# A change to a kernel

A Trainium2 kernel in raw Bass. Each change is traced through the code before it is run; then its result is given, and at the end why.

## The inputs

From the reference program:

~~~python
D_MODEL = 1024
BATCH = 1
SEQ = 512
DEPTH = 1
CHUNK = 64
N_MEM = 256
EPS = 1e-6
A_HEADS = 16
A_KV_HEADS = 2
A_HEAD_DIM = 64
A_GROUP = A_HEADS // A_KV_HEADS
WINDOW = 128
WIN_CHUNKS = WINDOW // CHUNK
KEY_SPAN = WIN_CHUNKS * CHUNK
REL_BUCKETS = 32
REL_MAX_DIST = WINDOW
X_HEADS = 4
X_HEAD_DIM = 128
POOL_WINDOWS = (2, 4, 8, 16)
POOL_GROUPS = len(POOL_WINDOWS)
POOL_GROUP_DIM = 128
POOL_WIDTH = POOL_GROUPS * POOL_GROUP_DIM
N_BRANCH = 3
D_FF = -(-8 * D_MODEL // 768) * 256
A_Q = A_HEADS * A_HEAD_DIM
A_KV = A_KV_HEADS * A_HEAD_DIM
X_Q = X_HEADS * X_HEAD_DIM
IN_COLS = A_Q + 2 * A_KV + X_Q + POOL_WIDTH + N_BRANCH * D_MODEL
kernel_name = "hybrid_swa_sink_pool_memxattn_block"
_drawn_inputs = setup_inputs
def setup_inputs(seed: int = 0) -> dict:
    key = jax.random.key(seed)
    ks = jax.random.split(key, 24)
    f32 = jnp.float32
    def nrm(k, shape, fan_in):
        return jax.random.normal(k, shape, f32) * (fan_in ** -0.5)
    def gain(k, shape):
        return jnp.ones(shape, f32) + 0.02 * jax.random.normal(k, shape, f32)
    L = DEPTH
    return {
        "x": jax.random.normal(ks[0], (BATCH, SEQ, D_MODEL), f32),
        "mem": jax.random.normal(ks[1], (BATCH, N_MEM, D_MODEL), f32),
        "norm_mix_pre": gain(ks[2], (L, D_MODEL)),
        "norm_mix_post": gain(ks[3], (L, D_MODEL)),
        "norm_mem": gain(ks[4], (L, D_MODEL)),
        "w_in": nrm(ks[5], (L, D_MODEL, IN_COLS), D_MODEL),
        "rel_bias": 0.1 * jax.random.normal(ks[6], (REL_BUCKETS, A_HEADS), f32),
        "attn_sinks": 0.5 * jax.random.normal(ks[7], (L, A_HEADS), f32),
        "w_mem_kv": nrm(ks[8], (L, D_MODEL, 2 * X_Q), D_MODEL),
        "w_pool_map": nrm(ks[9], (L, POOL_GROUPS, POOL_GROUP_DIM, POOL_GROUP_DIM), POOL_GROUP_DIM),
        "pool_scale": gain(ks[10], (L, POOL_WIDTH)),
        "w_branch_a": nrm(ks[11], (L, A_Q, D_MODEL), A_Q),
        "w_branch_x": nrm(ks[12], (L, X_Q, D_MODEL), X_Q),
        "w_branch_p": nrm(ks[13], (L, POOL_WIDTH, D_MODEL), POOL_WIDTH),
        "w_out": nrm(ks[14], (L, D_MODEL, D_MODEL), D_MODEL),
        "norm_ffn_pre": gain(ks[15], (L, D_MODEL)),
        "norm_ffn_post": gain(ks[16], (L, D_MODEL)),
        "w_ffn_gate": nrm(ks[17], (L, D_MODEL, D_FF), D_MODEL),
        "w_ffn_up": nrm(ks[18], (L, D_MODEL, D_FF), D_MODEL),
        "w_ffn_down": nrm(ks[19], (L, D_FF, D_MODEL), D_FF),
    }
def setup_inputs(seed=0):
    import zlib
    import numpy as np
    out = dict(_drawn_inputs(seed))
    spreads = {}
    factors = {'norm_mix_pre': 3.073,
     'norm_mix_post': 3.653,
     'norm_mem': 8.0,
     'rel_bias': 14.997,
     'attn_sinks': 64.0,
     'pool_scale': 9.841,
     'norm_ffn_pre': 3.447,
     'norm_ffn_post': 51.976}
    for name, (base, spread) in spreads.items():
        noise = np.random.default_rng([zlib.crc32(name.encode()), seed]).standard_normal(out[name].shape)
        drawn = base * np.exp(spread * noise) if base else spread * noise
        out[name] = __import__('jax').numpy.asarray(drawn.astype(out[name].dtype))
    for name, factor in factors.items():
        out[name] = (out[name] * factor).astype(out[name].dtype)
    return out
~~~

## The kernel

This version passes the check below. Parts that the changes do not touch are left out, as marked.

~~~python
import math
from contextlib import ExitStack
import numpy as np
import concourse.bass as bass
from concourse import mybir
F32 = mybir.dt.float32
F32R = mybir.dt.float32r
BF16 = mybir.dt.bfloat16
ALU = mybir.AluOpType
ACT = mybir.ActivationFunctionType
AX_X = mybir.AxisListType.X
P = 128
SEQ, D, N_MEM = 512, 1024, 256
TT, MT, KT = SEQ // P, N_MEM // P, D // P
CHUNK = 64
NC_ = SEQ // CHUNK
A_HEADS, HD, GROUPS = 16, 64, 2
KEYS = 2 * CHUNK
X_HEADS = 4
# ... lines 20 to 23 left out
EPS = 1e-6
# ... lines 25 to 30 left out
PIN_COL = QX_COL + X_HEADS * P
GATE_COL = PIN_COL + 4 * P
A_UNITS = GROUPS * NC_
X_UNITS = X_HEADS * 2
# ... lines 35 to 42 stand in the diff
    nb, n = REL_BUCKETS // 2, np.abs(rel)
    exact = nb // 2
    large = exact + (np.log(np.maximum(n, 1) / exact) / np.log(KEYS / exact) * (nb - exact)).astype(np.int32)
    ids = (rel > 0) * nb + np.where(n < exact, n, np.minimum(large, nb - 1))
# ... lines 47 to 53 stand in the diff
    steps += [[("pin", g)] for g in range(4)]
    def gates(jp):
        return [[("gate", 6 * jp + 2 * b + i)] for b in range(3) for i in range(2)]
    def merge(jp):
        a = [[("a", 2 * jp)], [("a", 2 * jp + 1)]]
# ... lines 59 to 64 stand in the diff
    n = len(steps)
    stream = [("step", s) for s in range(n)]
    for c, at in ((1, n - 2), (0, n - 6)):
        stream[at:at] = [("out", 2 * c), ("out", 2 * c + 1)]
    stream += [("out", k) for k in range(4, KT)]
# ... lines 70 to 76 stand in the diff
    NS = len(steps)
    tiles = [t for s in steps for t in s]
    tile_no = {t: n for n, t in enumerate(tiles)}
    step_end = np.cumsum([len(s) for s in steps]).tolist()
    at_stream = {g: n for n, g in enumerate(stream)}
    UNIT0 = steps.index([("q", 5)])
# ... lines 83 to 89 stand in the diff
    def row_bcast(v, n=D):
        return ap(v, 0, [[0, P], [1, n]])
    BASE = 16512
    def sb(name, kb, shape, dt=F32):
        return nc.alloc_sbuf_tensor_at(name, shape, dt, offset=BASE + int(kb * KB))
    raw = [sb(f"raw{i}", 8 * i, [P, 2, 1024]) for i in range(2)]
# ... lines 96 to 98 left out
    hT_hi, hT_lo = sb("hT_hi", 40, [P, KT, SEQ], F32R), sb("hT_lo", 56, [P, KT, SEQ], F32R)
    memT_hi, memT_lo = sb("memT_hi", 72, [P, KT, N_MEM], F32R), sb("memT_lo", 80, [P, KT, N_MEM], F32R)
    gates = sb("gates", 72, [P, 12, SEQ])
    k_dup = sb("k_dup", 96, [P, GROUPS, CHUNK + SEQ])
    v_c = sb("v_c", 100.5, [P, NC_, P])
    bias = sb("bias", 104.5, [P, GROUPS, 4, KEYS])
    mv = sb("mv", 108.5, [P, MT, X_HEADS, P])
    probs = [sb(f"probs{i}", 112.5 + 2 * i, [P, 4, P]) for i in range(2)]
    probsT = sb("probsT", 116.5, [P, 4, P])
    pooled = [sb(f"pooled{i}", 118.5 + 2.0625 * i, [P, PAD + SEQ]) for i in range(4)]
    vT = sb("vT", 118.5, [P, CHUNK + SEQ])
# ... lines 110 to 118 stand in the diff
    op_hi, op_lo = sb("op_hi", 176, [P, 4, SEQ], F32R), sb("op_lo", 184, [P, 4, SEQ], F32R)
    mvT = sb("mvT", 176, [P, X_HEADS, N_MEM])
# ... lines 121 to 124 left out
    mk = sb("mk", 200, [P, X_HEADS, N_MEM])
# ... lines 126 to 140 left out
    wd_hi = [sb(f"wd_hi{k}", a, [P, D], F32R) for k, a in enumerate(down_at)]
    wd_lo = [sb(f"wd_lo{k}", a + 4, [P, D], F32R) for k, a in enumerate(down_at)]
# ... lines 143 to 149 stand in the diff
        small_at[0] += 32 * math.ceil(4 * int(np.prod(shape[1:])) / 32) / KB
        return t
    sink = small("sink", [P, GROUPS, 4])
# ... lines 153 to 158 stand in the diff
    row_max = [small(f"row_max{i}", [P, 4]) for i in range(2)]
    neg_max = [small(f"neg_max{i}", [P, 4]) for i in range(2)]
    sink_gap = [small(f"sink_gap{i}", [P, 4]) for i in range(2)]
    row_sum = [small(f"row_sum{i}", [P, 4]) for i in range(2)]
    denom = [small(f"denom{i}", [P, 4]) for i in range(2)]
# ... lines 164 to 170 stand in the diff
        pair = [ctx.enter_context(nc.psum_tensor(f"pair{i}", [P, 2, SEQ], F32)) for i in range(4)]
        def bk(i):
            return pair[i // 2][:, i % 2, :]
        def row_bank(t, h):
            return bk(2 * PAIR_OF[t] + h)
        scores = pair[2]
# ... lines 177 to 183 stand in the diff
        rel_loaded, rel_built, rel_saved, bias_loaded = (sem(n) for n in ("rel_loaded", "rel_built", "rel_saved", "bias_loaded"))
        smalls_loaded = sem("smalls_loaded")
# ... lines 186 to 192 stand in the diff
        scores_full, scores_read, neg_max_ready, exps_done = (sem(n) for n in ("scores_full", "scores_read", "neg_max_ready", "exps_done"))
        probs_ready, probs_turned, probsT_ready = (sem(n) for n in ("probs_ready", "probs_turned", "probsT_ready"))
        o_full, o_hi_done, o_split = sem("o_full"), sem("o_hi_done"), sem("o_split")
        pool_diff_ready, map_hi_done = sem("pool_diff_ready"), sem("map_hi_done")
        sigmoid_ready, mixed_ready, mrg_hi_done, mrg_split = (sem(n) for n in ("sigmoid_ready", "mixed_ready", "mrg_hi_done", "mrg_split"))
        out_full, rows_gained, x1_ready = sem("out_full"), sem("rows_gained"), sem("x1_ready")
        ffn_full, silu_ready, prod_ready, f_hi_done, f_split = (sem(n) for n in ("ffn_full", "silu_ready", "prod_ready", "f_hi_done", "f_split"))
        down_used, down_full, result_ready, stored = (sem(n) for n in ("down_used", "down_full", "result_ready", "stored"))
# ... lines 201 to 205 left out
        def chunk_halves(first):
            kind, n = first
            if kind in ("out", "down"):
                w = w_out if kind == "out" else w_down
                return [w[P * (n + i):P * (n + i + 1), :] for i in range(2)]
            if kind == "ffn":
                v, col = (gate_v, up_v)[(n // 2) % 2], 2 * P * (n // 4)
            else:
                t, i = steps[n][0]
                if t == "p":
                    return [v[:, :, P * i:P * i + 2 * P] for v in (wp_v, wx_v)]
                if t == "mem":
                    v, col = w_mem_v, P * i
                elif t == "a":
                    v, col = wa_v, P * i
                elif t == "gate":
                    v, col = w_in_v, GATE_COL + D * (i % 6 // 2) + 2 * P * (i // 6)
                else:
                    v, col = w_in_v, {"k": K_COL, "q": 0, "qx": QX_COL, "pin": PIN_COL}[t] + P * i
            return [v[:, 4 * h:4 * h + 4, col:col + 2 * P] for h in range(2)]
        def raw_view(s):
            r = raw[s // 2 % 2]
            if stream[s][0] in ("out", "down"):
                return r[:, s % 2, :]
            return r[:, :, :].rearrange("p a (k c) -> p (a k) c", c=2 * P)[:, :, P * (s % 2):P * (s % 2) + P]
        def split_at(s):
            kind, n = stream[s]
            if kind == "step":
                return w_hi[n % 3][:, :, :], w_lo[n % 3][:, :, :]
            if kind == "ffn":
                return w_hi[n % 4][:, :, :], w_lo[n % 4][:, :, :]
            if kind == "out":
                return wo_hi[n][:, :], wo_lo[n][:, :]
            return wd_hi[n % ND][:, :], wd_lo[n % ND][:, :]
        def wait_split_free(eng, s):
            kind, n = stream[s]
            if kind == "step" and n >= 3:
                eng.wait_ge(tile_full, step_end[n - 3])
            elif kind == "out" and n < 4:
                eng.wait_ge(tile_full, tile_no[("gate", 23)] + 1)
            elif kind == "out":
                eng.wait_ge(tile_full, len(tiles))
                eng.wait_ge(mrg_split, KT)
            elif kind == "ffn" and n < 3:
                eng.wait_ge(tile_full, len(tiles))
            elif kind == "ffn" and n == 3:
                eng.wait_ge(out_full, TT)
            elif kind == "down" and n == 0:
                eng.wait_ge(rows_turned, E_V + 2 * TT)
            elif kind == "down" and n < 4:
                eng.wait_ge(ffn_full, 2 * FT - 4 + n)
            elif kind == "down" and n < ND:
# ... lines 258 to 266 stand in the diff
            eng.wait_ge(weights_hi, s + 1)
            hi, lo = split_at(s)
            eng.tensor_tensor(lo, raw_view(s), hi.bitcast(F32), ALU.subtract).then_inc(weights_split, 1)
# ... lines 270 to 275 left out
        def o_at(u, hi):
            kind, a, b = unit_of(u)
            if kind == "a":
                return (oa_hi if hi else oa_lo)[:, 4 * a:4 * a + 4, CHUNK * b:CHUNK * b + CHUNK]
            return (ox_hi if hi else ox_lo)[:, a, 2 * P * b:2 * P * b + 2 * P]
        def o_psum(u):
# ... lines 282 to 296 stand in the diff
            return t[:, bass.ds(n, 1), :].rearrange("p a b -> p (a b)")
        block = ctx.enter_context(nc.Block())
# ... lines 299 to 324 stand in the diff
            sp.dma_start(rel_dram, rel_row[:, :]).then_inc(rel_saved, 16)
            for i in range(4 * GROUPS):
                if i % 3 == 0:
                    load_chunk(6 + i // 3)
                if i == 0:
                    sp.wait_ge(rel_saved, 16)
# ... lines 331 to 338 left out
            sp.wait_ge(tile_full, len(tiles))
            for t in range(TT):
                sp.dma_start(x1[:, t, :], x[P * t:P * t + P, :]).then_inc(x_again[t], 16)
            sp.dma_start(g_post_b[:, :], row_bcast(g_mix_post)).then_inc(gain_loaded["post"], 16)
            sp.dma_start(g_ffn_pre_b[:, :], row_bcast(g_ffn_pre)).then_inc(gain_loaded["ffn_pre"], 16)
            for c in range(FFN0 // 2, FFN0 // 2 + 2):
                load_chunk(c)
            with sp.Fori(1, FT // 2) as f:
                for j, v in enumerate((gate_v, up_v)):
                    c = FFN0 // 2 + j
                    sp.wait_ge(weights_split, 2 * c - 2 + 4 * f)
                    for h in range(2):
                        sp.dma_start(raw[c % 2][:, h, :].rearrange("p (k n) -> p k n", k=4),
                                     v[:, 4 * h:4 * h + 4, bass.ds(2 * P * f, 2 * P)]).then_inc(raw_in[c % 2], 16)
            sp.wait_ge(x1_ready, TT)
            sp.dma_start(g_post_b[:, :], row_bcast(g_ffn_post)).then_inc(gain_loaded["ffn_post"], 16)
            for c in range(at_stream[("down", 0)] // 2, chunks):
                load_chunk(c)
            for t in range(TT):
                for h in range(2):
                    sp.wait_ge(result_ready, 2 * t + h + 1)
                    sp.dma_start(out[P * t:P * t + P, 512 * h:512 * h + 512], x1[:, t, 512 * h:512 * h + 512])\
                      .then_inc(stored, 16)
            sp.wait_ge(stored, 32 * TT)
# ... lines 363 to 369 stand in the diff
            pool.wait_ge(pool_chain, 1)
            pool.affine_select(out=ident[:, :], in_=ident[:, :], compare_op=ALU.not_equal, fill=1.0, base=0,
# ... lines 372 to 376 left out
            def link(ins):
                chain[0] += 1
                ins.then_inc(pool_chain, 1)
                pool.wait_ge(pool_chain, chain[0])
            def inverse_rms(n):
                c = norm_part[n]
                pool.wait_ge(squares_summed, c + 1)
                link(pool.tensor_scalar(meansq[:, n:n + 1], part_meansq[:, c:c + 1], 1.0, EPS, ALU.mult, ALU.add))
                if norm_parts[n] == 2:
                    pool.wait_ge(squares_summed, c + 2)
# ... lines 387 to 393 stand in the diff
                pool.memset(pooled[i][:, 0:PAD], 0.0).then_inc(pads_ready, 1)
            pool.wait_ge(pads_ready, 6)
            for g, w in enumerate(POOL_WINDOWS):
                src = pooled[g % 2]
                pool.wait_ge(tile_copied, copied_no[("pin", g)])
                if g >= 1:
                    pool.wait_ge(tile_full, tile_no[("map", g - 1)] + 1)
# ... lines 401 to 408 left out
                pool.tensor_tensor(diff[:, PAD:], diff[:, PAD:], src[:, PAD:], ALU.subtract).then_inc(pool_diff_ready, 1)
            for n in range(NORM_MIX, NORM_MIX + 3 * TT):
                inverse_rms(n)
        def diff_at(g):
# ... lines 413 to 418 stand in the diff
            act.activation(warm[:, :], minus_half[:, :], ACT.Square).then_inc(warmed, 1)
            def mean_square(src, n, scratch, h=0):
                c = norm_part[n] + h
                act.activation(scratch, src, ACT.Square, scale=1.0 / math.sqrt(D),
                               accum_out=part_meansq[:, c:c + 1]).then_inc(squares_summed, 1)
                act.wait_ge(squares_summed, c + 1)
            def turn_hi(e):
                act.wait_ge(rows_turned, e + 1)
                act.activation(turned_at(e, True), as4(bk(4 + e % 4)), ACT.Copy).then_inc(turned_hi, 1)
            def probsT_copy(u):
# ... lines 429 to 431 left out
                act.activation(probsT[:, :, :], as4(bk(6)), ACT.Copy).then_inc(probsT_ready, 1)
# ... lines 433 to 449 left out
            def o_hi(u):
                act.wait_ge(o_full, u + 1)
                act.activation(o_at(u, True), o_psum(u), ACT.Copy).then_inc(o_hi_done, 1)
            def take(t):
                kind, i = t
                n = tile_no[t]
# ... lines 456 to 463 stand in the diff
                        for half in range(2):
                            ins = act.activation(k_dup[64 * half:64 * half + 64, g, CHUNK:],
                                                 src[64 * g:64 * g + 64, :], ACT.Copy)
                    ins.then_inc(tile_copied, 1)
                elif kind == "v":
                    act.activation(vT[:, CHUNK:], src, ACT.Copy).then_inc(tile_copied, 1)
                elif kind == "q":
                    act.activation(q[:, i // 2, :, i % 2, :], src.rearrange("p (c t) -> p c t", c=NC_), ACT.Copy)\
                        .then_inc(tile_copied, 1)
                elif kind == "qx":
                    act.activation(qx[:, i, :], src, ACT.Copy).then_inc(tile_copied, 1)
                elif kind == "pin":
# ... lines 476 to 478 left out
                    act.activation(pooled[i % 2][:, PAD:], src, ACT.Copy).then_inc(tile_copied, 1)
                elif kind == "gate":
                    if i >= 12:
                        act.wait_ge(mrg_split, 2 * (i // 6) - 2)
                    act.activation(gates[:, i % 12, :], src, ACT.Copy).then_inc(tile_copied, 1)
                elif kind == "map":
                    act.activation(op_hi[:, i, :], src, ACT.Copy, scale=scale_p[:, i:i + 1]).then_inc(map_hi_done, 1)
            def sigmoids(j):
                for b in range(3):
                    i = 6 * (j // 2) + 2 * b + j % 2
                    act.wait_ge(tile_copied, copied_no[("gate", i)])
                    v = gates[:, i % 12, :]
                    act.activation(v, v, ACT.Sigmoid).then_inc(sigmoid_ready, 1)
            def merged_hi(j):
                act.wait_ge(mixed_ready, j + 1)
# ... lines 494 to 507 stand in the diff
            done = 2
            for s in range(NS):
# ... lines 510 to 520 left out
                    probsT_copy(u - 1)
                if s >= 1:
# ... lines 523 to 531 stand in the diff
                    exps(u)
                if steps[s][0][0] == "a":
                    sigmoids(steps[s][0][1])
# ... lines 535 to 590 left out
        def _(dve):
            chain = [0]
            def link(ins):
                chain[0] += 1
                ins.then_inc(vec_chain, 1)
                dve.wait_ge(vec_chain, chain[0])
            def norm_rows(dst, src, n, gain):
                dve.wait_ge(rstd_ready, n + 1)
                dve.scalar_tensor_tensor(out=dst, in0=src, scalar=rstd[:, n:n + 1], in1=gain, op0=ALU.mult,
                                         op1=ALU.mult).then_inc(rows_normed, 1)
            def turn_lo(e):
                dve.wait_ge(turned_hi, e + 1)
                dve.tensor_tensor(turned_at(e, False), as4(bk(4 + e % 4)), turned_at(e, True).bitcast(F32),
# ... lines 604 to 610 stand in the diff
                dve.wait_ge(scores_full, u + 1)
                if kind == "a":
# ... lines 613 to 620 left out
                    dve.scalar_tensor_tensor(out=pr[:, :, :].rearrange("p (a b) k -> p a b k", a=2),
# ... lines 622 to 624 left out
                                             op0=ALU.mult, op1=ALU.add).then_inc(scores_read, 1)
# ... lines 626 to 653 left out
            def map_lo(g):
                dve.wait_ge(map_hi_done, g + 1)
                dve.scalar_tensor_tensor(out=op_lo[:, g, :], in0=bk(tile_no[("map", g)] % 4), scalar=scale_p[:, g:g + 1],
                                         in1=op_hi[:, g, :].bitcast(F32), op0=ALU.mult, op1=ALU.subtract)\
                   .then_inc(tile_merged, 1)
            def merge(t):
# ... lines 660 to 663 left out
                dve.wait_ge(tile_full, n + 1)
# ... lines 665 to 667 left out
                dst = mixed[j % 2] if kind == "a" else part
                dve.tensor_tensor(dst[:, :], bk(n % 4), gate, ALU.mult).then_inc(tile_merged, 1)
                dve.wait_ge(tile_merged, merged_no[t])
                if kind != "a":
                    ins = dve.tensor_tensor(mixed[j % 2][:, :], mixed[j % 2][:, :], part[:, :], ALU.add)
# ... lines 673 to 676 left out
            def merged_lo(j):
                dve.wait_ge(mrg_hi_done, j + 1)
# ... lines 679 to 698 stand in the diff
            for s in range(NS):
# ... lines 700 to 706 left out
                if s - 1 == X_AFTER[-1]:
                    turned_x(TT - 1)
# ... lines 709 to 722 stand in the diff
                    dve.wait_ge(rel_loaded, 16)
                    ranges = bucket_ranges()
                    for n, (a, b, bucket) in enumerate(ranges):
# ... lines 726 to 729 left out
                if s == 11:
# ... lines 731 to 740 stand in the diff
                merge(t)
            for j in (KT - 2, KT - 1):
                merged_lo(j)
            def gained(t, h, n, number):
                dve.wait_ge(squares_summed, norm_part[n] + h + 1)
                dve.tensor_tensor(y[t % 2][:, 512 * h:512 * h + 512], row_bank(t, h),
                                  g_post_b[:, 512 * h:512 * h + 512], ALU.mult).then_inc(rows_gained, 1)
# ... lines 748 to 751 left out
            def h2_lo(t):
                for h in range(2):
                    dve.wait_ge(turned_hi, E_X + 2 * t + h + 1)
                    dst = (slice(None), slice(4 * h, 4 * h + 4), slice(P * t, P * t + P))
                    dve.tensor_tensor(h2T_lo[dst], as4(row_bank(t, h)), h2T_hi[dst].bitcast(F32), ALU.subtract)\
                       .then_inc(turned_split, 1)
# ... lines 758 to 808 left out
            for t in range(TT):
# ... lines 810 to 813 left out
                dve.wait_ge(rstd_ready, NORM_POST + t + 1)
                for h in range(2):
                    add_rows(t, NORM_POST + t, 512 * h, 512 * h + 512).then_inc(result_ready, 1)
        @block.tensor
        def _(pe):
# ... lines 819 to 825 left out
            def turn_to(dst, src):
                for i in range(4):
                    ins = pe.transpose(dst[:, P * i:P * i + P], src[:, P * i:P * i + P], ident[:, :])
# ... lines 829 to 835 stand in the diff
                kind, i = t
                n = tile_no[t]
                dst = bk(n % 4)
                if n >= 4:
                    before = tiles[n - 4]
                    if before in copied_no:
                        pe.wait_ge(tile_copied, copied_no[before])
                    else:
                        pe.wait_ge(tile_merged, merged_no[before])
                if kind == "map":
# ... lines 846 to 851 stand in the diff
                if s == 0:
                    pe.wait_ge(half_split, 1)
                else:
                    pe.wait_ge(weights_split, at_stream[("step", s)] + 1)
                if kind == "mem":
                    xhi, xlo, dst = memT_hi, memT_lo, dst[:, 0:N_MEM]
                elif kind in ("a", "p", "x"):
# ... lines 859 to 866 stand in the diff
                    pe.wait_ge(o_split, A_UNITS)
                if kind == "p":
                    pe.wait_ge(tile_merged, merged_no[("map", 3)])
                if kind == "x":
                    pe.wait_ge(o_split, UNITS)
# ... lines 872 to 880 stand in the diff
                        midway()
                ins.then_inc(tile_full, 1)
            def unit_scores(u):
# ... lines 884 to 886 left out
                else:
                    pe.wait_ge(turned_split, E_V)
                if kind == "a":
                    pe.wait_ge(tile_copied, copied_no[("q", 4 * a + 3)])
# ... lines 891 to 895 left out
                else:
                    pe.wait_ge(tile_copied, copied_no[("qx", a)])
# ... lines 898 to 901 left out
            def unit_turn(u):
# ... lines 903 to 905 left out
                for i in range(4):
                    dst = i if u < A_UNITS else 2 * (i % 2) + i // 2
                    ins = pe.transpose(bk(6)[:, P * dst:P * dst + P], probs[u % 2][:, i, :], ident[:, :])
                ins.then_inc(probs_turned, 1)
            def unit_out(u):
# ... lines 911 to 918 left out
                else:
                    for m in range(MT):
                        ins = pe.matmul(bk(7)[:, 0:2 * P], mv[:, m, a, :], probsT[:, 2 * m:2 * m + 2, :],
                                        start=(m == 0), stop=(m == MT - 1))
                ins.then_inc(o_full, 1)
            def warm_up(n, bank):
# ... lines 925 to 940 stand in the diff
                    unit_scores(u)
                midway = (lambda: unit_turn(u - 1)) if 0 <= u - 1 < UNITS else None
                for t in steps[s]:
# ... lines 944 to 946 left out
                    unit_out(u - 1)
# ... lines 948 to 954 stand in the diff
                        e = E_X + m
                        pe.wait_ge(turned_split, e - 3)
                        for h in range(X_HEADS):
                            ins = pe.transpose(bk(4 + e % 4)[:, P * h:P * h + P], mvT[:, h, P * m:P * m + P], ident[:, :])
                        ins.then_inc(rows_turned, 1)
                    for half in range(2):
                        e = E_MV + half
                        pe.wait_ge(turned_split, e - 3)
                        for i in range(4):
                            c = 4 * half + i
# ... lines 965 to 971 stand in the diff
                if t == 1:
                    pe.wait_ge(tile_merged, merged_no[tiles[-1]])
                for k in range(KT):
                    if t == 0:
                        pe.wait_ge(weights_split, at_stream[("out", k)] + 1)
# ... lines 977 to 1020 left out
            for t in range(TT):
                for h in range(2):
                    for k in range(FT - TAIL, FT):
                        if t == 0 and h == 0:
                            pe.wait_ge(weights_split, at_stream[("down", k)] + 1)
# ... lines 1026 to 1031 left out
def kernel(**inputs):
# ... lines 1033 to 1036 left out
    for name in _INS:
        a = np.ascontiguousarray(inputs[name])
        if name != "rel_bias":
            a = a[0]
        if name == "rel_bias":
# ... lines 1042 to 1047 stand in the diff
        arrays[f"in_{name}"] = a
        args.append(nc.dram_tensor(f"in_{name}", a.shape, mybir.dt.from_np(a.dtype), kind="ExternalInput").ap())
    result = nc.dram_tensor("result", (SEQ, D), F32, kind="ExternalOutput").ap()
# ... lines 1051 to 1053 left out
~~~

## The check

Each version is built for the chip and then run in the instruction-level simulator with its race detector on. The run must end, and the outputs must be finite and agree with the reference within bounds. A version can fail by a data race, a semaphore race, a deadlock, NaN or inf, wrong values, a read of memory that it has not written, or a refusal by the build. The simulator fills memory that was never written with NaN and refuses most reads of bytes that still belong to an earlier tile.

## Change 1, to the kernel above

~~~diff
--- before.py
+++ after.py
@@ -35,8 +35,9 @@
 UNITS = A_UNITS + X_UNITS
 KB = 1024
 PAIR_OF = (2, 0, 1, 3)
-WARM_UP = (30, 0, 3)
-X_AFTER = (2, 3, 5, 6)
+WARM_UP = (12, 28)
+X_AT = 2
+X_AFTER = (3, 4, 5, 6)
 TAIL = 8
 def bucket_ranges():
     rel = np.arange(-(KEYS - 1), CHUNK)[::-1]
@@ -47,7 +48,7 @@
     cuts = [0] + [i for i in range(1, len(ids)) if ids[i] != ids[i - 1]] + [len(ids)]
     return [(a, b, int(ids[a])) for a, b in zip(cuts, cuts[1:])]
 def plan():
-    steps = [[("mem", h)] for h in range(2 * X_HEADS)]
+    steps = [[("mem", h)] for h in (4, 5, 6, 7, 0, 1, 2, 3)]
     steps += [[("k", 0)], [("v", 0)]]
     steps += [[("q", j)] for j in range(8)]
     steps += [[("qx", h)] for h in range(X_HEADS)]
@@ -59,6 +60,8 @@
         return a + [[("p", j), ("x", j)] for j in (2 * jp, 2 * jp + 1)]
     steps += gates(0) + gates(1)
     steps += merge(0) + gates(2) + merge(1) + gates(3) + merge(2) + merge(3)
+    steps[3].append(("mem_sum", 0))
+    steps[4].append(("mem_scale", 0))
     first = steps.index([("pin", 0)])
     for g in range(4):
         steps[first + 3 + 2 * g].append(("map", g))
@@ -70,7 +73,7 @@
     stream += [("ffn", e) for e in range(2 * FT)]
     stream += [("down", k) for k in range(FT)]
     return steps, stream
-def encoder_block(nc, x, mem, g_mix_pre, g_mix_post, g_mem, w_in, rel_bias, sinks, w_mem_kv, w_pool_map,
+def encoder_block(nc, x, mem_t, g_mix_pre, g_mix_post, g_mem, w_in, rel_bias, sinks, w_mem_kv, w_pool_map,
                   pool_scale, w_branch_a, w_branch_x, w_branch_p, w_out, g_ffn_pre, g_ffn_post,
                   w_gate, w_up, w_down, out):
     steps, stream = plan()
@@ -83,7 +86,8 @@
     copied_kinds = ("mem", "k", "v", "q", "qx", "pin", "gate")
     copied_no, merged_no = {}, {}
     for t in tiles:
-        d = copied_no if t[0] in copied_kinds else merged_no
+        by_act = t[0] in copied_kinds and not (t[0] == "mem" and t[1] < X_HEADS)
+        d = copied_no if by_act else merged_no
         d[t] = len(d) + 1
     def ap(t, offset, pattern):
         return bass.AP(t.tensor, t.offset + offset, pattern)
@@ -110,9 +114,11 @@
     mrg_hi, mrg_lo = sb("mrg_hi", 96, [P, KT, SEQ], F32R), sb("mrg_lo", 112, [P, KT, SEQ], F32R)
     oa_hi, oa_lo = sb("oa_hi", 128, [P, 8, SEQ], F32R), sb("oa_lo", 144, [P, 8, SEQ], F32R)
     x_in = sb("x_in", 128, [P, TT, D])
-    mem_in = sb("mem_in", 144, [P, MT, D])
+    memT_in = sb("memT_in", 144, [P, KT, N_MEM])
     square0 = sb("square0", 152, [P, D])
-    g_mem_b = sb("g_mem_b", 156, [P, D])
+    mem_sq = sb("mem_sq", 160, [P, KT, N_MEM])
+    diag = sb("diag", 168, [P, MT, P])
+    mem_scale = sb("mem_scale", 169, [P, N_MEM])
     q = sb("q", 160, [P, 4, NC_, 2, CHUNK])
     g_mix_pre_b = sb("g_mix_pre_b", 172, [P, D])
     ox_hi, ox_lo = sb("ox_hi", 160, [P, 4, SEQ], F32R), sb("ox_lo", 168, [P, 4, SEQ], F32R)
@@ -143,7 +149,7 @@
     w_map = sb("w_map", 204, [P, 4, P])
     square1 = sb("square1", 204, [P, D], BF16)
     ident = sb("ident", 206, [P, P])
-    gain_row, ones_row = sb("gain_row", 188, [1, D]), sb("ones_row", 196, [1, P])
+    gain_row, ones = sb("gain_row", 188, [1, D]), sb("ones", 196, [P, P])
     small_at = [206.5]
     def small(name, shape):
         t = sb(name, small_at[0], shape)
@@ -153,6 +159,7 @@
     scale_p = small("scale_p", [P, 4])
     inv_count = small("inv_count", [P, PAD])
     minus_half, warm = small("minus_half", [P, 1]), small("warm", [P, 1])
+    inv_d, g_mem_c = small("inv_d", [P, 1]), small("g_mem_c", [P, KT])
     part_meansq = small("part_meansq", [P, 26])
     meansq = small("meansq", [P, 20])
     rstd = small("rstd", [P, 20])
@@ -164,7 +171,7 @@
     inv_denom = [small(f"inv_denom{i}", [P, 4]) for i in range(2)]
     assert small_at[0] <= 207.8
     rel_dram = nc.dram_tensor("rel_scratch", [A_HEADS, 192], F32, kind="Internal").ap()
-    NORM_MEM, NORM_X, NORM_MIX, NORM_POST = 0, MT, MT + TT, MT + 3 * TT
+    NORM_X, NORM_MIX, NORM_POST, NORM_MEM = 0, TT, 3 * TT, 4 * TT
     norm_parts = [1] * NORM_MIX + [2, 1] * TT + [2] * TT
     norm_part = [sum(norm_parts[:n]) for n in range(len(norm_parts))]
     with ExitStack() as ctx:
@@ -177,7 +184,7 @@
         def sem(name):
             return ctx.enter_context(nc.semaphore(name))
         raw_in = [sem(f"raw_in{i}") for i in range(2)]
-        mem_loaded = [sem(f"mem_loaded{i}") for i in range(MT)]
+        mem_loaded = [sem(f"mem_loaded{i}") for i in range(2)]
         x_loaded = [sem(f"x_loaded{i}") for i in range(TT)]
         x_again = [sem(f"x_again{i}") for i in range(TT)]
         gain_loaded = {n: sem(f"gain_{n}") for n in ("mem", "pre", "post", "ffn_pre", "ffn_post")}
@@ -186,7 +193,10 @@
         consts_ready, pads_ready, warmed = sem("consts_ready"), sem("pads_ready"), sem("warmed")
         ones_ready, gain_spread, gain_copied = sem("ones_ready"), sem("gain_spread"), sem("gain_copied")
         pool_chain, vec_chain = sem("pool_chain"), sem("vec_chain")
-        weights_hi, weights_split, half_split = sem("weights_hi"), sem("weights_split"), sem("half_split")
+        weights_hi, weights_split = sem("weights_hi"), sem("weights_split")
+        half_in, half_hi, half_split = sem("half_in"), sem("half_hi"), sem("half_split")
+        mem_hi_done, mem_split = sem("mem_hi_done"), sem("mem_split")
+        mem_summed, mem_mean_ready, mem_rstd_ready, diag_ready = (sem(n) for n in ("mem_summed", "mem_mean_ready", "mem_rstd_ready", "diag_ready"))
         squares_summed, rstd_ready = sem("squares_summed"), sem("rstd_ready")
         rows_normed, rows_turned, turned_hi, turned_split = (sem(n) for n in ("rows_normed", "rows_turned", "turned_hi", "turned_split"))
         tile_full, tile_copied, tile_merged = sem("tile_full"), sem("tile_copied"), sem("tile_merged")
@@ -258,9 +268,11 @@
                 eng.wait_ge(ffn_full, 2 * FT)
             elif kind == "down":
                 eng.wait_ge(down_used, n - ND + 1)
+        def raw_count(c):
+            return 32 * (c // 2 + 1) - (16 if c % 2 == 0 else 0)
         def split_hi(eng, s):
             if s % 2 == 0:
-                eng.wait_ge(raw_in[s // 2 % 2], 32 * (s // 4 + 1))
+                eng.wait_ge(raw_in[s // 2 % 2], raw_count(s // 2))
             wait_split_free(eng, s)
             eng.activation(split_at(s)[0], raw_view(s), ACT.Copy).then_inc(weights_hi, 1)
         def split_lo(eng, s):
@@ -282,15 +294,14 @@
             v = bk(7)[:, 0:2 * P]
             return v.rearrange("p (j q) -> p j q", j=4) if u < A_UNITS else v
         def turned_at(e, hi):
-            t, h = (e // 2, e % 2) if e < 2 * MT else (e // 2 - MT, e % 2)
-            dst = ((memT_hi, memT_lo) if e < 2 * MT else (hT_hi, hT_lo))[0 if hi else 1]
-            return dst[:, 4 * h:4 * h + 4, P * t:P * t + P]
+            t, h = e // 2, e % 2
+            return (hT_hi if hi else hT_lo)[:, 4 * h:4 * h + 4, P * t:P * t + P]
         def as4(v):
             return v.rearrange("p (j q) -> p j q", j=4)
-        E_MEM, E_X = 2 * MT, 2 * MT + 2 * TT
+        E_X = 2 * TT
         E_MV, E_V = E_X + 2, E_X + 4
         FFN0 = at_stream[("ffn", 0)]
-        RAW_FFN = [32 * ((FFN0 + 4 + 2 * h) // 4 + 1) for h in range(2)]
+        RAW_FFN = [raw_count((FFN0 + 4 + 2 * h) // 2) for h in range(2)]
         def ffn_raw(i):
             return raw_view(FFN0 + i)
         def f_tile(t, n):
@@ -299,26 +310,32 @@
         @block.sync
         def _(sp):
             chunks = len(stream) // 2
+            def load_half(c, h, signal):
+                src, dst = chunk_halves(stream[2 * c])[h], raw[c % 2][:, h, :]
+                if len(src.shape) == 3:
+                    dst = dst.rearrange("p (k n) -> p k n", k=4)
+                sp.dma_start(dst, src).then_inc(signal, 16)
             def load_chunk(c):
                 if c >= 2:
                     sp.wait_ge(weights_split, 2 * c - 2)
-                for h, src in enumerate(chunk_halves(stream[2 * c])):
-                    dst = raw[c % 2][:, h, :]
-                    if len(src.shape) == 3:
-                        dst = dst.rearrange("p (k n) -> p k n", k=4)
-                    sp.dma_start(dst, src).then_inc(raw_in[c % 2], 16)
-            for m in range(MT):
-                sp.dma_start(mem_in[:, m, :], mem[P * m:P * m + P, :]).then_inc(mem_loaded[m], 16)
-            sp.dma_start(g_mem_b[:, :], row_bcast(g_mem)).then_inc(gain_loaded["mem"], 16)
-            load_chunk(0)
+                for h in range(2):
+                    load_half(c, h, raw_in[c % 2])
+            def load_x(t):
+                sp.dma_start(x_in[:, t, :], x[P * t:P * t + P, :]).then_inc(x_loaded[t], 16)
+            for h, signal in enumerate((half_in, raw_in[0])):
+                sp.dma_start(memT_in[:, 4 * h:4 * h + 4, :], mem_t[:, 4 * h:4 * h + 4, :]).then_inc(mem_loaded[h], 16)
+                load_half(0, h, signal)
             load_chunk(1)
-            for t in range(TT):
-                sp.dma_start(x_in[:, t, :], x[P * t:P * t + P, :]).then_inc(x_loaded[t], 16)
+            load_x(0)
+            load_x(1)
+            load_chunk(2)
+            load_x(2)
+            load_x(3)
             for half in range(2):
                 sp.dma_start(sink[64 * half:64 * half + 64, :, :], ap(sinks, 8 * half, [[0, 64], [4, 2], [1, 4]]))\
                   .then_inc(smalls_loaded, 16)
             sp.dma_start(scale_p[:, :], pool_scale).then_inc(smalls_loaded, 16)
-            for c in range(2, 6):
+            for c in range(3, 6):
                 load_chunk(c)
             sp.dma_start(w_map[:, :, :], w_pool_map.rearrange("g c d -> c g d")).then_inc(smalls_loaded, 16)
             sp.wait_ge(rel_built, 1)
@@ -363,7 +380,8 @@
         @block.gpsimd
         def _(pool):
             pool.memset(ident[:, :], 0.0).then_inc(pool_chain, 1)
-            pool.memset(ones_row[:, :], 1.0).then_inc(ones_ready, 1)
+            pool.memset(ones[:, :], 1.0).then_inc(ones_ready, 1)
+            pool.memset(inv_d[:, :], 1.0 / D).then_inc(ones_ready, 1)
             pool.memset(minus_half[:, :], -0.5).then_inc(consts_ready, 1)
             for i in range(PAD):
                 pool.memset(inv_count[:, i:i + 1], 1.0 / (i + 1)).then_inc(consts_ready, 1)
@@ -387,7 +405,25 @@
                     link(pool.tensor_tensor(meansq[:, n:n + 1], meansq[:, n:n + 1], part_meansq[:, c + 1:c + 2], ALU.add))
                 pool.tensor_tensor(rstd[:, n:n + 1], meansq[:, n:n + 1], minus_half[:, :], ALU.pow)\
                     .then_inc(rstd_ready, 1)
-            for n in range(MT + TT):
+            def mem_sum_of_squares():
+                for h in range(2):
+                    pool.wait_ge(mem_loaded[h], 16)
+                    v = memT_in[:, 4 * h:4 * h + 4, :]
+                    link(pool.tensor_tensor(mem_sq[:, 4 * h:4 * h + 4, :], v, v, ALU.mult))
+                for n in (4, 2, 1):
+                    ins = pool.tensor_tensor(mem_sq[:, 0:n, :], mem_sq[:, 0:n, :], mem_sq[:, n:2 * n, :], ALU.add)
+                    if n > 1:
+                        link(ins)
+                    else:
+                        ins.then_inc(mem_summed, 1)
+            mem_sum_of_squares()
+            for n in range(TT):
+                if n == 2:
+                    pool.wait_ge(mem_mean_ready, 1)
+                    for m in range(MT):
+                        c = NORM_MEM + m
+                        pool.tensor_tensor(rstd[:, c:c + 1], meansq[:, c:c + 1], minus_half[:, :], ALU.pow)\
+                            .then_inc(mem_rstd_ready, 1)
                 inverse_rms(n)
             pool.wait_ge(rows_turned, E_V)
             for i in range(4):
@@ -413,6 +449,7 @@
             return pooled[2 + (g + 1) % 2]
         @block.scalar
         def _(act):
+            act.dma_start(g_mem_c[:, :], g_mem).then_inc(gain_loaded["mem"], 16)
             act.dma_start(gain_row[:, :], ap(g_mix_pre, 0, [[D, 1], [1, D]])).then_inc(gain_loaded["pre"], 16)
             act.dma_start(relT[:, :], rel_bias).then_inc(rel_loaded, 16)
             act.wait_ge(consts_ready, 1)
@@ -456,8 +493,7 @@
                 src = bk(n % 4)
                 act.wait_ge(tile_full, n + 1)
                 if kind == "mem":
-                    dst = mk[:, i, :] if i < X_HEADS else mvT[:, i - X_HEADS, :]
-                    act.activation(dst, src[:, 0:N_MEM], ACT.Copy).then_inc(tile_copied, 1)
+                    act.activation(mvT[:, i - X_HEADS, :], src[:, 0:N_MEM], ACT.Copy).then_inc(tile_copied, 1)
                 elif kind == "k":
                     act.wait_ge(pads_ready, 2)
                     for g in range(GROUPS):
@@ -494,14 +530,17 @@
                 act.activation(mrg_hi[:, j, :], mixed[j % 2][:, :], ACT.Copy).then_inc(mrg_hi_done, 1)
             def turned_x(t):
                 for h in range(2):
-                    turn_hi(E_MEM + 2 * t + h)
-            for m in range(MT):
-                act.wait_ge(mem_loaded[m], 16)
-                mean_square(mem_in[:, m, :], NORM_MEM + m, square0[:, :])
-            for m in range(MT):
-                for h in range(2):
-                    turn_hi(2 * m + h)
-                split_hi(act, m)
+                    turn_hi(2 * t + h)
+            act.wait_ge(gain_loaded["mem"], 16)
+            for h, (loaded, n, done_hi) in enumerate(((half_in, 16, half_hi), (raw_in[0], 16, weights_hi))):
+                act.wait_ge(mem_loaded[h], 16)
+                for k in range(4 * h, 4 * h + 4):
+                    act.activation(memT_hi[:, k, :], memT_in[:, k, :], ACT.Copy, scale=g_mem_c[:, k:k + 1])\
+                       .then_inc(mem_hi_done, 1)
+                act.wait_ge(loaded, n)
+                ks = slice(4 * h, 4 * h + 4)
+                act.activation(split_at(0)[0][:, ks, :], raw_view(0)[:, ks, :], ACT.Copy).then_inc(done_hi, 1)
+            split_hi(act, 1)
             act.wait_ge(gain_spread, 2)
             act.activation(g_mix_pre_b[:, :], pair[1][:, :, :].rearrange("p a b -> p (a b)"), ACT.Copy)\
                .then_inc(gain_copied, 1)
@@ -523,9 +562,10 @@
                     for t in steps[s - 1]:
                         if t in copied_no or t[0] == "map":
                             take(t)
-                if s < TT:
-                    act.wait_ge(x_loaded[s], 16)
-                    mean_square(x_in[:, s, :], NORM_X + s, square0[:, :])
+                if X_AT <= s < X_AT + TT:
+                    t = s - X_AT
+                    act.wait_ge(x_loaded[t], 16)
+                    mean_square(x_in[:, t, :], NORM_X + t, square0[:, :])
                 if s - 1 in X_AFTER[:-1]:
                     turned_x(X_AFTER.index(s - 1))
                 if 0 <= u < UNITS:
@@ -604,7 +644,7 @@
                                   ALU.subtract).then_inc(turned_split, 1)
             def turned_x(t):
                 for h in range(2):
-                    turn_lo(E_MEM + 2 * t + h)
+                    turn_lo(2 * t + h)
             def maxima(u):
                 kind, a, b = unit_of(u)
                 pr, mx = probs[u % 2], row_max[u % 2]
@@ -679,20 +719,39 @@
                 dve.tensor_tensor(mrg_lo[:, j, :], mixed[j % 2][:, :], mrg_hi[:, j, :].bitcast(F32), ALU.subtract)\
                    .then_inc(mrg_split, 1)
                 dve.wait_ge(mrg_split, j + 1)
+            def mem_evicted(t):
+                kind, i = t
+                n = tile_no[t]
+                src = bk(n % 4)
+                dve.wait_ge(tile_full, n + 1)
+                if kind == "mem_sum":
+                    c = NORM_MEM
+                    ins = dve.tensor_scalar(meansq[:, c:c + MT], src[:, 0:MT], 1.0, EPS, ALU.mult, ALU.add)
+                    ins.then_inc(tile_merged, 1)
+                    dve.wait_ge(tile_merged, merged_no[t])
+                    dve.tensor_copy(meansq[:, c:c + MT], meansq[:, c:c + MT]).then_inc(mem_mean_ready, 1)
+                elif kind == "mem_scale":
+                    dve.tensor_copy(mem_scale[:, :], src[:, 0:N_MEM]).then_inc(tile_merged, 1)
+                    dve.wait_ge(tile_merged, merged_no[t])
+                else:
+                    dve.tensor_tensor(mk[:, i, :], src[:, 0:N_MEM], mem_scale[:, :], ALU.mult).then_inc(tile_merged, 1)
+            def mem_diagonal():
+                for m in range(MT):
+                    dve.wait_ge(mem_rstd_ready, m + 1)
+                    dve.tensor_scalar(diag[:, m, :], ident[:, :], rstd[:, NORM_MEM + m:NORM_MEM + m + 1], None, ALU.mult)\
+                       .then_inc(diag_ready, 1)
             dve.wait_ge(gain_loaded["mem"], 16)
-            for m in range(MT):
-                norm_rows(mem_in[:, m, :], mem_in[:, m, :], NORM_MEM + m, g_mem_b[:, :])
-            turn_lo(0)
-            turn_lo(1)
-            dve.wait_ge(weights_hi, 1)
             hi, lo = split_at(0)
-            for h, signal in enumerate((half_split, weights_split)):
-                if h == 1:
-                    turn_lo(2)
+            for h, (hi_done, signal) in enumerate(((half_hi, half_split), (weights_hi, weights_split))):
+                for k in range(4 * h, 4 * h + 4):
+                    dve.wait_ge(mem_hi_done, k + 1)
+                    dve.scalar_tensor_tensor(out=memT_lo[:, k, :], in0=memT_in[:, k, :], scalar=g_mem_c[:, k:k + 1],
+                                             in1=memT_hi[:, k, :].bitcast(F32), op0=ALU.mult, op1=ALU.subtract)\
+                       .then_inc(mem_split, 1)
+                dve.wait_ge(hi_done, 1)
                 ks = slice(4 * h, 4 * h + 4)
                 dve.tensor_tensor(lo[:, ks, :], raw_view(0)[:, ks, :], hi[:, ks, :].bitcast(F32), ALU.subtract)\
                    .then_inc(signal, 1)
-            turn_lo(3)
             split_lo(dve, 1)
             dve.wait_ge(gain_copied, 1)
             done = 2
@@ -709,14 +768,19 @@
                 while done < stream_upto(s):
                     split_lo(dve, done)
                     done += 1
-                if s < TT:
-                    norm_rows(x_in[:, s, :], x_in[:, s, :], NORM_X + s, g_mix_pre_b[:, :])
+                if X_AT <= s < X_AT + TT:
+                    t = s - X_AT
+                    norm_rows(x_in[:, t, :], x_in[:, t, :], NORM_X + t, g_mix_pre_b[:, :])
                 if s >= 1:
                     for t in steps[s - 1]:
                         if t[0] == "map":
                             map_lo(t[1])
                         elif t[0] in "axp":
                             merge(t)
+                        elif t in merged_no:
+                            mem_evicted(t)
+                if s == 4:
+                    mem_diagonal()
                 if s - 1 in X_AFTER[:-1]:
                     turned_x(X_AFTER.index(s - 1))
                 if s == X_AFTER[-1] + 1:
@@ -731,10 +795,12 @@
                     for e in range(E_X, E_V):
                         dve.wait_ge(rows_turned, e + 1)
                         if e < E_MV:
-                            dst = mv[:, e - E_X, :, :]
+                            c = NORM_MEM + e - E_X
+                            ins = dve.tensor_scalar(mv[:, e - E_X, :, :], as4(bk(4 + e % 4)), rstd[:, c:c + 1], None,
+                                                    ALU.mult)
                         else:
-                            dst = v_c[:, 4 * (e - E_MV):4 * (e - E_MV) + 4, :]
-                        dve.tensor_copy(dst, as4(bk(4 + e % 4))).then_inc(turned_split, 1)
+                            ins = dve.tensor_copy(v_c[:, 4 * (e - E_MV):4 * (e - E_MV) + 4, :], as4(bk(4 + e % 4)))
+                        ins.then_inc(turned_split, 1)
                 if 0 <= u < UNITS:
                     normalise(u)
             for t in steps[NS - 1]:
@@ -829,7 +895,7 @@
                 ins.then_inc(rows_turned, 1)
             def turn_rows(src, e):
                 pe.wait_ge(rows_normed, e // 2 + 1)
-                if E_MEM <= e:
+                if e >= 4:
                     pe.wait_ge(turned_split, e - 3)
                 turn_to(bk(4 + e % 4), src)
             def tile(t, s, midway=None):
@@ -846,6 +912,18 @@
                     pe.wait_ge(pool_diff_ready, i + 1)
                     pe.matmul(dst, w_map[:, i, :], diff_at(i)[:, PAD:], start=True, stop=True).then_inc(tile_full, 1)
                     return
+                if kind == "mem_sum":
+                    pe.wait_ge(mem_summed, 1)
+                    for m in range(MT):
+                        ins = pe.matmul(dst[:, m:m + 1], mem_sq[:, 0, P * m:P * m + P], inv_d[:, :], start=True, stop=True)
+                    ins.then_inc(tile_full, 1)
+                    return
+                if kind == "mem_scale":
+                    pe.wait_ge(diag_ready, MT)
+                    for m in range(MT):
+                        ins = pe.matmul(dst[:, P * m:P * m + P], ones[:, :], diag[:, m, :], start=True, stop=True)
+                    ins.then_inc(tile_full, 1)
+                    return
                 whi, wlo = w_hi[s % 3], w_lo[s % 3]
                 if s == 2:
                     pe.wait_ge(gain_copied, 1)
@@ -859,8 +937,6 @@
                     xhi, xlo = {"a": (oa_hi, oa_lo), "p": (op_hi, op_lo), "x": (ox_hi, ox_lo)}[kind]
                 else:
                     xhi, xlo = hT_hi, hT_lo
-                if s == 0:
-                    pe.wait_ge(turned_split, E_MEM - 1)
                 if kind == "k":
                     pe.wait_ge(turned_split, E_X)
                 if kind == "a":
@@ -872,9 +948,10 @@
                 ks = {"p": range(4), "x": range(4, 8)}.get(kind, range(8))
                 for k in ks:
                     kx = k - 4 if kind == "x" else k
+                    if s == 0:
+                        pe.wait_ge(mem_split, k + 1)
                     if s == 0 and k == 4:
                         pe.wait_ge(weights_split, 1)
-                        pe.wait_ge(turned_split, E_MEM)
                     ins = three(dst, whi[:, k, :], wlo[:, k, :], xhi[:, kx, :], xlo[:, kx, :],
                                 k == ks[0], k == ks[-1])
                     if midway and k == ks[len(ks) // 2 - 1]:
@@ -925,16 +1002,13 @@
                 for _ in range(n):
                     pe.transpose(bk(bank)[:, 0:P], ident[:, :], ident[:, :])
             pe.wait_ge(consts_ready, PAD + 2)
-            for m in range(MT):
-                warm_up(WARM_UP[m], 7)
-                for h in range(2):
-                    turn_rows(mem_in[:, m, 512 * h:512 * h + 512], 2 * m + h)
-            pe.wait_ge(ones_ready, 1)
+            warm_up(WARM_UP[0], 7)
+            pe.wait_ge(ones_ready, 2)
             pe.wait_ge(gain_loaded["pre"], 16)
             for h in range(2):
-                pe.matmul(bk(2 + h), ones_row[:, :], gain_row[:, 512 * h:512 * h + 512], start=True, stop=True)\
+                pe.matmul(bk(2 + h), ones[0:1, :], gain_row[:, 512 * h:512 * h + 512], start=True, stop=True)\
                   .then_inc(gain_spread, 1)
-                warm_up(WARM_UP[MT], 1)
+            warm_up(WARM_UP[1], 7)
             for s in range(NS):
                 u = s - UNIT0
                 if 0 <= u < UNITS:
@@ -948,7 +1022,7 @@
                 if s in X_AFTER:
                     t = X_AFTER.index(s)
                     for h in range(2):
-                        turn_rows(x_in[:, t, 512 * h:512 * h + 512], E_MEM + 2 * t + h)
+                        turn_rows(x_in[:, t, 512 * h:512 * h + 512], 2 * t + h)
                 if s == 10:
                     pe.wait_ge(tile_copied, copied_no[("v", 0)])
                     for m in range(MT):
@@ -965,7 +1039,7 @@
                             ins = pe.transpose(bk(4 + e % 4)[:, P * i:P * i + P], vT[:, CHUNK * c:CHUNK * c + P], ident[:, :])
                         ins.then_inc(rows_turned, 1)
             def turn_h2(t):
-                pe.wait_ge(rows_normed, MT + TT + t + 1)
+                pe.wait_ge(rows_normed, TT + t + 1)
                 for h in range(2):
                     turn_to(row_bank(t, h), y[t % 2][:, 512 * h:512 * h + 512])
             for t in range(TT):
@@ -1042,6 +1116,10 @@
             a = a.T
         elif name == "pool_scale":
             a = a.reshape(4, P).T
+        elif name == "mem":
+            a = a.T.reshape(KT, P, N_MEM).transpose(1, 0, 2)
+        elif name == "norm_mem":
+            a = a.reshape(KT, P).T
         elif name == "attn_sinks":
             a = a.reshape(GROUPS, 2, 2, 2).transpose(2, 0, 3, 1)
         a = np.ascontiguousarray(a)
~~~

### Trace

1. The hunks in order:
 - Constants: `WARM_UP = (12, 28)`, `X_AT = 2`, `X_AFTER = (3, 4, 5, 6)`.
 - `plan`: mem order 4,5,6,7,0,1,2,3; `mem_sum` is appended to step 3 and `mem_scale` to step 4. The argument becomes `mem_t`.
 - `copied_no`/`merged_no`: mem 0..3 move to the merged side.
 - SBUF: `memT_in` 144, `mem_sq` 160, `diag` 168, `mem_scale` 169; `ones` [P,P] at 196; smalls `inv_d`, `g_mem_c`.
 - Norm numbering: `NORM_X` 0, `NORM_MIX` 4, `NORM_POST` 12, `NORM_MEM` 16.
 - Semaphores: `half_in`, `half_hi`, `mem_hi_done`, `mem_split`, `mem_summed`, `mem_mean_ready`, `mem_rstd_ready`, `diag_ready`.
 - `raw_count`, `turned_at`, `E_X = 8`.
 - sync: half loads, x loads interleaved with chunks.
 - gpsimd: `ones`, `inv_d`, `mem_sum_of_squares`, and a mem rstd block at `n == 2`.
 - scalar: `g_mem_c` load, mem hi split, x squares shifted by `X_AT`.
 - vector: mem lo split, `mem_evicted`, `mem_diagonal`, shifted `norm_rows`, `mv` scaled by rstd.
 - tensor: `mem_sum` and `mem_scale` tiles, new waits, renumbered turns.
 - host: transposed mem and gain layouts.

2. Tile numbering. `steps[3]` is `[("mem", 7), ("mem_sum", 0)]` and `steps[4]` is `[("mem", 0), ("mem_scale", 0)]`. Tiles are 0..3 = mem 4..7, 4 = mem_sum, 5 = mem 0, 6 = mem_scale, 7..9 = mem 1..3, 10 = k, 11 = v, 12 = q0. The copied numbers are mem 4..7 → 1..4, then k 5. The merged numbers are mem_sum 1, mem 0 2, mem_scale 3, mem 1..3 4..6. Banks are `n % 4`, and PE waits for tile n-4 under whichever semaphore its dictionary names, so bank 0 is freed for mem_sum by `tile_copied` 1. These counts agree.

3. Raw counting. Chunk 0 puts only its second half on `raw_in[0]`: 16 after chunk 0, 48 after chunk 2, 80 after chunk 4. `raw_count(0) = 16`, `raw_count(2) = 48`; `raw_count(1) = 32`, `raw_count(3) = 64`. The even ring is short by the 16 that went to `half_in`, and the formula subtracts it. The count holds.

4. SBUF overlaps. `q` covers 160–176 KB, over `mem_sq` (160–168), `diag` (168–169) and `mem_scale` (169–170). Could a q copy overwrite a live buffer? q0 is tile 12; its copy waits `tile_full` 13, which follows the mem_sum matmuls that read `mem_sq`. Bytes 168–172 are written by q4 and q5, tiles 16 and 17. Tile 13 waits `merged_no[("mem", 3)]` = 6, the last reader of `mem_scale`, so the later copies come after it. No conflict there.

5. Front end. ACT's two mem halves wait `mem_loaded[h]` and the gain, then `half_in` 16 or `raw_in[0]` 16. DVE waits `mem_hi_done` k+1 and `half_hi` or `weights_hi` 1. PE at step 0 waits `half_split` 1 and `mem_split` k+1, then `weights_split` 1 at k = 4. The increments on `mem_split` follow the order of k, and each of these waits has an increment upstream that does not depend on PE.

6. Turn numbering. `turn_rows` waits `rows_normed` e//2+1, and e = 2t+h gives t+1. `E_X = 8`, mv uses e = 8, 9 in banks 4, 5, and v uses 10, 11 in banks 6, 7. `turn_h2` waits TT+t+1, matching four earlier `norm_rows`. The mem rows are gone from every one of these counts.

7. Pool's new wait. Pool runs:
 `for n in range(TT): if n == 2: pool.wait_ge(mem_mean_ready, 1) ... inverse_rms(n)`.
 `inverse_rms` ends with `.then_inc(rstd_ready, 1)`. After n = 0 and n = 1, `rstd_ready` is 2. The mem pow instructions increment `mem_rstd_ready`, not `rstd_ready`. So `rstd_ready` 3 needs `mem_mean_ready` 1 first.

8. Who raises `mem_mean_ready`? Only DVE, in `mem_evicted` for `mem_sum`: `dve.tensor_copy(meansq[...]).then_inc(mem_mean_ready, 1)`. It is called from `for t in steps[s - 1]`, and mem_sum stands in `steps[3]`, so the call comes in DVE's iteration s = 4.

9. Order within DVE's iteration. `if X_AT <= s < X_AT + TT: t = s - X_AT; norm_rows(...)` comes before the `steps[s - 1]` loop.
 - s = 2: t = 0, waits `rstd_ready` 1; evictions from steps[1]: mem 5 belongs to ACT.
 - s = 3: t = 1, waits 2; steps[2] holds mem 6 only.
 - s = 4: t = 2, and `norm_rows` does `dve.wait_ge(rstd_ready, n + 1)` with n = `NORM_X` + 2 = 2, thus 3. The mem_sum eviction stands below that wait.

10. Question: can anything break this circle? Pool waits on DVE's eviction; DVE waits on Pool's `inverse_rms(2)`. ACT's sums for x reach `squares_summed` 3 without helping, since Pool is not yet at that wait. `rstd_ready` has its increments in `inverse_rms`, and the later calls (`NORM_MIX` onward) stand after this loop on Pool. Both waits are in the instruction streams of their own engines. The Trainium skill's page on the big picture states that each engine has its own instruction stream and program counter and that engines meet only through semaphores, so neither stream can pass its blocked wait. DVE stands at `rstd_ready >= 3` with the value 2; Pool at `mem_mean_ready >= 1` with 0. Timing cannot change this.

11. Remaining place: the order inside `steps[4]`. At s = 5 DVE would call `mem_evicted(("mem", 0))`, which reads `mem_scale`, before `mem_evicted(("mem_scale", 0))`, which first writes it. That is a read of never-written bytes, also independent of schedule, but it lies in iteration 5, behind the wait of step 9.

12. Forecast. Two faults are certain. The earlier is the circle between Pool at n = 2 and DVE at s = 4; the unwritten `mem_scale` read comes later in DVE's stream and is not reached. The run is expected to stop with DVE and Pool waiting on each other.

Verdict before the run: it deadlocks (chance of passing: 2 in 100).

### Result

The version deadlocked.

~~~text
DeadlockException: Deadlock detected!
simulate(): machine quiescent with 53 timeline(s) still parked — deadlock:
  core 0 I-1528: parked on SemWait { wait: SyncWait { sync_type: semaphore, id: 142, ant_name: Some("rstd_ready"), wait_mode: sem_ge_imm, wait_value: Some(3), wait_reg: None }, receive_overhead_ns: 7 }
  core 0 I-201: parked on SemWait { wait: SyncWait { sync_type: semaphore, id: 131, ant_name: Some("weights_split"), wait_mode: sem_ge_imm, wait_value: Some(8), wait_reg: None }, receive_overhead_ns: 0 }
  core 0 I-2731: parked on SemWait { wait: SyncWait { sync_type: semaphore, id: 140, ant_name: Some("diag_ready"), wait_mode: sem_ge_imm, wait_value: Some(2), wait_reg: None }, receive_overhead_ns: 29 }
[cut]
~~~

## Trying a fix

Step 10 found this: the vector engine is parked at `rstd_ready` 3, the tensor engine consequently at `diag_ready` 2. The message is cut, so Pool's wait is not shown. Moving both tiles and `mem_diagonal` one step earlier cures this and step 11's read while keeping `steps[4][0]`.

~~~diff
--- before.py
+++ after.py
@@ -61,6 +61,6 @@
     steps += gates(0) + gates(1)
     steps += merge(0) + gates(2) + merge(1) + gates(3) + merge(2) + merge(3)
-    steps[3].append(("mem_sum", 0))
-    steps[4].append(("mem_scale", 0))
+    steps[2].append(("mem_sum", 0))
+    steps[3].append(("mem_scale", 0))
     first = steps.index([("pin", 0)])
     for g in range(4):
@@ -780,5 +780,5 @@
                         elif t in merged_no:
                             mem_evicted(t)
-                if s == 4:
+                if s == 3:
                     mem_diagonal()
                 if s - 1 in X_AFTER[:-1]:
~~~

At `s == 3` the vector engine needs only `rstd_ready` 2, then evicts `mem_sum` and builds `diag`; `mem_scale` is evicted at 4, before mem 0 at 5. Tile and merge numbers are derived from `steps`, and tile 3 follows the `gain_copied` wait. The risk is the unprinted `stream_upto`: a split for step 6 demanded at `s == 3` would wait for `mem_scale`. Hidden buffer overlaps are a smaller risk. Chance of passing: 85 in 100.

The patched version passed the check.

The pass confirms that both moves together end the stop, and the checked run met no unwritten `mem_scale`; neither hunk was tested alone, nor was the patched version run on a chip. It cures both faults and adds no semaphore or wait. It gives up one tile of slack: the tensor engine now needs `mem_summed` after mem 6 and `diag_ready` after mem 7, before the first x turns.

## Why change 1 failed

An engine's increment must stand, in its own stream, before any wait of that engine that can be met only after that increment. This follows from what the trace takes from the Trainium skill's page on the big picture: each engine has its own instruction stream, and engines meet only through semaphores. Before the change Pool's `inverse_rms` loop waited for ACT's `squares_summed` and for no semaphore that DVE raises.

The second fault has its own rule: an engine meets its instructions in stream order, so the eviction that writes `mem_scale` has to precede the first that reads it.

A chip would hang too: the Trainium skill's page on debugging hangs lists an unsatisfiable set of semaphore waits as a cause.

The trace in hindsight. The forecast was right. Steps 7 to 9 decided it. Step 10's remark that ACT's sums "reach `squares_summed` 3" rests partly on left-out lines of ACT's loop, but the circle does not need it. Step 11's second fault, the read of `mem_scale` before its first write, was not seen in a run, since DVE stops at s = 4. The patched version does not have it: `mem_scale` stands in `steps[3]` and is evicted at s = 4, mem 0 at s = 5.

To carry over. When a change makes one engine wait on a value that another engine produces, list the waits that stand before that production in the producer's stream, in the same iteration and earlier, and check that none needs, directly or through a third engine, an increment standing after the new wait.
